# Output projection: interleaved order of the first two column groups, with all merged-activation transposes moved to the Vector engine

A Trainium2 kernel in Tile, reviewed for correctness before it was run.

## The reference

~~~python
import math
import jax, jax.numpy as jnp
from jax import lax
import numpy as np
D_MODEL = 2048
BATCH = 1
SEQ = 256
DEPTH = 2
MEM_LEN = 256
D_BRANCH = 1024
N_BRANCH = 4
S5_GROUP = 16
S5_GROUPS = D_BRANCH // S5_GROUP
S5_STATE = 64
ML_HEADS = 4
ML_HEAD_DIM = D_BRANCH // ML_HEADS
ML_CHUNK = 128
ML_CONV = 4
DA_HEADS = 8
DA_HEAD_DIM = 64
DA_V_DIM = 2 * DA_HEAD_DIM
DA_BLOCK = 128
XA_HEADS = 4
XA_HEAD_DIM = D_BRANCH // XA_HEADS
ROPE_THETA = 10000.0
EPS = 1e-6
IN_SPLITS = (D_BRANCH, D_BRANCH,
             D_BRANCH, D_BRANCH, D_BRANCH, D_BRANCH, D_BRANCH,
             ML_HEADS, ML_HEADS,
             D_BRANCH, D_BRANCH, D_BRANCH, D_BRANCH,
             D_BRANCH, D_BRANCH,
             N_BRANCH * D_MODEL)
D_IN = sum(IN_SPLITS)
kernel_name = 'hybrid_s5_mlstm_diffattn_memxattn'
def split_cols(y, sizes):
    idx = np.cumsum(sizes)[:-1].tolist()
    return jnp.split(y, idx, axis=-1)
def rms_norm(x, g):
    xf = x.astype(jnp.float32)
    y = xf * lax.rsqrt(jnp.mean(xf * xf, axis=-1, keepdims=True) + EPS)
    return (y * g.astype(jnp.float32)).astype(x.dtype)
def rope_tables(seq, dim):
    inv = 1.0 / (ROPE_THETA ** (jnp.arange(0, dim, 2, dtype=jnp.float32) / dim))
    ang = jnp.arange(seq, dtype=jnp.float32)[:, None] * inv[None, :]
    return jnp.cos(ang), jnp.sin(ang)
def apply_rope(x, cos, sin):
    x1, x2 = jnp.split(x.astype(jnp.float32), 2, axis=-1)
    shape = (1, cos.shape[0]) + (1,) * (x.ndim - 3) + (cos.shape[1],)
    c = cos.reshape(shape)
    s = sin.reshape(shape)
    return jnp.concatenate([x1 * c - x2 * s, x2 * c + x1 * s], axis=-1).astype(x.dtype)
def s5_mixer(u, lam_re, lam_im, log_dt, b_re, b_im, c_re, c_im, d_skip, w_glu, b_glu):
    bsz, seq, _ = u.shape
    f32 = jnp.float32
    uf = u.astype(f32)
    lam = lax.complex(jnp.minimum(lam_re.astype(f32), -1e-4), lam_im.astype(f32))
    dt = jnp.exp(log_dt.astype(f32))[:, None]
    lam_bar = jnp.exp(lam * dt)
    b = lax.complex(b_re.astype(f32), b_im.astype(f32))
    b_bar = ((lam_bar - 1.0) / lam)[..., None] * b
    ug = uf.reshape(bsz, seq, S5_GROUPS, S5_GROUP).astype(jnp.complex64)
    bu = jnp.einsum('gpc,blgc->blgp', b_bar, ug)
    a = jnp.broadcast_to(lam_bar, (1, seq) + lam_bar.shape)
    def combine(e1, e2):
        a1, x1 = e1
        a2, x2 = e2
        return a1 * a2, a2 * x1 + x2
    _, states = lax.associative_scan(combine, (a, bu), axis=1)
    c = lax.complex(c_re.astype(f32), c_im.astype(f32))
    y = jnp.real(jnp.einsum('gcp,blgp->blgc', c, states)).reshape(bsz, seq, D_BRANCH)
    y = y + d_skip.astype(f32) * uf
    y = jax.nn.gelu(y).astype(u.dtype)
    return y * jax.nn.sigmoid(y @ w_glu + b_glu)
def mlstm_mixer(q, k, v, o_pre, i_pre, f_pre, conv_w, conv_b, b_i, b_f, norm_g):
    bsz, seq, _ = q.shape
    f32 = jnp.float32
    qk = jnp.concatenate([q, k], axis=-1)
    qk = lax.conv_general_dilated(qk, conv_w[:, None, :], window_strides=(1,),
                                  padding=((ML_CONV - 1, 0),),
                                  dimension_numbers=('NWC', 'WIO', 'NWC'),
                                  feature_group_count=2 * D_BRANCH) + conv_b
    q, k = jnp.split(jax.nn.silu(qk), 2, axis=-1)
    nc = seq // ML_CHUNK
    def heads(t):
        return t.astype(f32).reshape(bsz, nc, ML_CHUNK, ML_HEADS, ML_HEAD_DIM).transpose(1, 0, 3, 2, 4)
    def gates(t):
        return t.reshape(bsz, nc, ML_CHUNK, ML_HEADS).transpose(1, 0, 3, 2)
    qh = heads(q)
    kh = heads(k) * (ML_HEAD_DIM ** -0.5)
    vh = heads(v)
    ig = gates(i_pre.astype(f32) + b_i.astype(f32))
    lf = gates(jax.nn.log_sigmoid(f_pre.astype(f32) + b_f.astype(f32)))
    causal = jnp.tril(jnp.ones((ML_CHUNK, ML_CHUNK), dtype=bool))
    def step(carry, inp):
        cmat, nvec, m = carry
        qc, kc, vc, ic, fc = inp
        acum = jnp.cumsum(fc, axis=-1)
        gtot = acum[..., -1]
        dmat = jnp.where(causal, acum[..., :, None] - acum[..., None, :] + ic[..., None, :], -jnp.inf)
        inter = acum + m[..., None]
        m_row = jnp.maximum(jnp.max(dmat, axis=-1), inter)
        s = jnp.einsum('bhqd,bhkd->bhqk', qc, kc) * jnp.exp(dmat - m_row[..., None])
        sc = jnp.exp(inter - m_row)
        num = jnp.einsum('bhqk,bhkd->bhqd', s, vc) + sc[..., None] * jnp.einsum('bhqd,bhde->bhqe', qc, cmat)
        den = jnp.sum(s, axis=-1) + sc * jnp.einsum('bhqd,bhd->bhq', qc, nvec)
        h = num / jnp.maximum(jnp.abs(den), jnp.exp(-m_row))[..., None]
        kw_log = gtot[..., None] - acum + ic
        m_new = jnp.maximum(gtot + m, jnp.max(kw_log, axis=-1))
        kw = jnp.exp(kw_log - m_new[..., None])
        decay = jnp.exp(gtot + m - m_new)
        cmat = decay[..., None, None] * cmat + jnp.einsum('bhkd,bhke->bhde', kc * kw[..., None], vc)
        nvec = decay[..., None] * nvec + jnp.einsum('bhk,bhkd->bhd', kw, kc)
        return (cmat, nvec, m_new), h
    init = (jnp.zeros((bsz, ML_HEADS, ML_HEAD_DIM, ML_HEAD_DIM), f32),
            jnp.zeros((bsz, ML_HEADS, ML_HEAD_DIM), f32),
            jnp.zeros((bsz, ML_HEADS), f32))
    _, hs = lax.scan(step, init, (qh, kh, vh, ig, lf))
    hs = hs.transpose(1, 0, 3, 2, 4).reshape(bsz, seq, ML_HEADS, ML_HEAD_DIM)
    hs = rms_norm(hs, norm_g.reshape(ML_HEADS, ML_HEAD_DIM)).reshape(bsz, seq, D_BRANCH)
    return (jax.nn.sigmoid(o_pre.astype(f32)) * hs).astype(q.dtype)
def diff_attention(q, k, v, cos, sin, lq1, lk1, lq2, lk2, subln_g, lambda_init):
    bsz, seq, _ = q.shape
    f32 = jnp.float32
    q = apply_rope(q.reshape(bsz, seq, DA_HEADS, 2, DA_HEAD_DIM), cos, sin)
    k = apply_rope(k.reshape(bsz, seq, DA_HEADS, 2, DA_HEAD_DIM), cos, sin)
    v = v.reshape(bsz, seq, DA_HEADS, DA_V_DIM)
    lam = (jnp.exp(jnp.sum(lq1.astype(f32) * lk1.astype(f32)))
           - jnp.exp(jnp.sum(lq2.astype(f32) * lk2.astype(f32))) + lambda_init)
    scale = DA_HEAD_DIM ** -0.5
    kpos = jnp.arange(seq)
    def block(j):
        start = j * DA_BLOCK
        qb = lax.dynamic_slice_in_dim(q, start, DA_BLOCK, axis=1)
        s = jnp.einsum('bqhcd,bkhcd->bhcqk', qb, k).astype(f32) * scale
        qpos = start + jnp.arange(DA_BLOCK)
        s = jnp.where(kpos[None, :] <= qpos[:, None], s, -jnp.inf)
        p = jax.nn.softmax(s, axis=-1)
        attn = (p[:, :, 0] - lam * p[:, :, 1]).astype(v.dtype)
        return jnp.einsum('bhqk,bkhd->bqhd', attn, v)
    o = lax.map(block, jnp.arange(seq // DA_BLOCK))
    o = o.transpose(1, 0, 2, 3, 4).reshape(bsz, seq, DA_HEADS, DA_V_DIM)
    o = rms_norm(o, subln_g) * (1.0 - lambda_init)
    return o.reshape(bsz, seq, D_BRANCH)
def memory_attention(q, mem_n, w_kv):
    bsz, seq, _ = q.shape
    kmem, vmem = jnp.split(mem_n @ w_kv, 2, axis=-1)
    q = q.reshape(bsz, seq, XA_HEADS, XA_HEAD_DIM)
    kmem = kmem.reshape(bsz, -1, XA_HEADS, XA_HEAD_DIM)
    vmem = vmem.reshape(bsz, -1, XA_HEADS, XA_HEAD_DIM)
    s = jnp.einsum('blhd,bmhd->bhlm', q, kmem).astype(jnp.float32) * (XA_HEAD_DIM ** -0.5)
    p = jax.nn.softmax(s, axis=-1).astype(vmem.dtype)
    return jnp.einsum('bhlm,bmhd->blhd', p, vmem).reshape(bsz, seq, D_BRANCH)
def setup_inputs(seed: int = 0) -> dict:
    key = jax.random.key(seed)
    k = jax.random.split(key, 32)
    f32 = jnp.float32
    def nrm(i, shape, scale):
        return scale * jax.random.normal(k[i], shape, f32)
    def gain(i, shape):
        return 1.0 + nrm(i, shape, 0.02)
    G, P, C = S5_GROUPS, S5_STATE, S5_GROUP
    lam_im = jnp.broadcast_to(jnp.pi * jnp.arange(P, dtype=f32), (DEPTH, G, P)) + nrm(5, (DEPTH, G, P), 0.01)
    return {
        'x': nrm(0, (BATCH, SEQ, D_MODEL), 1.0),
        'mem': nrm(1, (BATCH, MEM_LEN, D_MODEL), 1.0),
        'g_pre': gain(2, (DEPTH, D_MODEL)),
        'w_in': nrm(3, (DEPTH, D_MODEL, D_IN), D_MODEL ** -0.5),
        's5_lam_re': -0.5 + nrm(4, (DEPTH, G, P), 0.01),
        's5_lam_im': lam_im,
        's5_log_dt': jax.random.uniform(k[6], (DEPTH, G), f32, minval=math.log(1e-3), maxval=math.log(1e-1)),
        's5_b_re': nrm(7, (DEPTH, G, P, C), (2 * C) ** -0.5),
        's5_b_im': nrm(8, (DEPTH, G, P, C), (2 * C) ** -0.5),
        's5_c_re': nrm(9, (DEPTH, G, C, P), (2 * P) ** -0.5),
        's5_c_im': nrm(10, (DEPTH, G, C, P), (2 * P) ** -0.5),
        's5_d': nrm(11, (DEPTH, D_BRANCH), 1.0),
        's5_w_glu': nrm(12, (DEPTH, D_BRANCH, D_BRANCH), D_BRANCH ** -0.5),
        's5_b_glu': nrm(13, (DEPTH, D_BRANCH), 0.01),
        'ml_conv_w': nrm(14, (DEPTH, ML_CONV, 2 * D_BRANCH), ML_CONV ** -0.5),
        'ml_conv_b': nrm(15, (DEPTH, 2 * D_BRANCH), 0.01),
        'ml_b_i': nrm(16, (DEPTH, ML_HEADS), 0.1),
        'ml_b_f': jnp.linspace(3.0, 6.0, ML_HEADS, dtype=f32)[None, :] + nrm(17, (DEPTH, ML_HEADS), 0.01),
        'ml_norm_g': gain(18, (DEPTH, D_BRANCH)),
        'da_lq1': nrm(19, (DEPTH, DA_HEAD_DIM), 0.1),
        'da_lk1': nrm(20, (DEPTH, DA_HEAD_DIM), 0.1),
        'da_lq2': nrm(21, (DEPTH, DA_HEAD_DIM), 0.1),
        'da_lk2': nrm(22, (DEPTH, DA_HEAD_DIM), 0.1),
        'da_subln_g': gain(23, (DEPTH, DA_V_DIM)),
        'g_mem': gain(24, (DEPTH, D_MODEL)),
        'xa_w_kv': nrm(25, (DEPTH, D_MODEL, 2 * D_BRANCH), D_MODEL ** -0.5),
        'w_branch': nrm(26, (DEPTH, N_BRANCH, D_BRANCH, D_MODEL), D_BRANCH ** -0.5),
        'w_out': nrm(27, (DEPTH, D_MODEL, D_MODEL), D_MODEL ** -0.5),
        'g_post': gain(28, (DEPTH, D_MODEL)),
    }
def reference(x, mem, g_pre, w_in, s5_lam_re, s5_lam_im, s5_log_dt, s5_b_re, s5_b_im, s5_c_re, s5_c_im,
              s5_d, s5_w_glu, s5_b_glu, ml_conv_w, ml_conv_b, ml_b_i, ml_b_f, ml_norm_g,
              da_lq1, da_lk1, da_lq2, da_lk2, da_subln_g, g_mem, xa_w_kv, w_branch, w_out, g_post):
    bsz, seq, _ = x.shape
    cos, sin = rope_tables(seq, DA_HEAD_DIM)
    for l in range(DEPTH):
        lambda_init = 0.8 - 0.6 * math.exp(-0.3 * l)
        h = rms_norm(x, g_pre[l])
        (s5_u, s5_z, ml_q, ml_k, ml_v, ml_o, ml_z, ml_i, ml_f,
         da_q, da_k, da_v, da_z, xa_q, xa_z, gate_pre) = split_cols(h @ w_in[l], IN_SPLITS)
        y_s5 = s5_mixer(s5_u, s5_lam_re[l], s5_lam_im[l], s5_log_dt[l], s5_b_re[l], s5_b_im[l],
                        s5_c_re[l], s5_c_im[l], s5_d[l], s5_w_glu[l], s5_b_glu[l]) * jax.nn.silu(s5_z)
        y_ml = mlstm_mixer(ml_q, ml_k, ml_v, ml_o, ml_i, ml_f, ml_conv_w[l], ml_conv_b[l],
                           ml_b_i[l], ml_b_f[l], ml_norm_g[l]) * jax.nn.silu(ml_z)
        y_da = diff_attention(da_q, da_k, da_v, cos, sin, da_lq1[l], da_lk1[l], da_lq2[l], da_lk2[l],
                              da_subln_g[l], lambda_init) * jax.nn.silu(da_z)
        y_xa = memory_attention(xa_q, rms_norm(mem, g_mem[l]), xa_w_kv[l]) * jax.nn.silu(xa_z)
        gates = jax.nn.sigmoid(gate_pre.reshape(bsz, seq, N_BRANCH, D_MODEL))
        branches = (y_s5, y_ml, y_da, y_xa)
        merged = gates[:, :, 0] * (branches[0] @ w_branch[l, 0])
        for b in range(1, N_BRANCH):
            merged = merged + gates[:, :, b] * (branches[b] @ w_branch[l, b])
        x = x + rms_norm(merged @ w_out[l], g_post[l])
    return x
_first_inputs = setup_inputs
def setup_inputs(seed=0):
    import zlib
    import numpy as np
    out = dict(_first_inputs(seed))
    spreads = {}
    factors = {'s5_lam_re': 200.0,
     's5_b_re': 109.472,
     's5_b_im': 109.512,
     's5_c_re': 107.536,
     's5_c_im': 108.92,
     's5_b_glu': 200.0,
     'ml_conv_b': 8.0,
     'ml_b_i': 64.0,
     'ml_norm_g': 96.619,
     'da_subln_g': 59.216,
     'g_mem': 8.0,
     's5_lam_im': 22.832,
     's5_log_dt': 23.976,
     'da_lk1': 5.415,
     'da_lq2': 3.316,
     's5_d': 2.787,
     's5_w_glu': 8.0}
    for name, (base, spread) in spreads.items():
        noise = np.random.default_rng([zlib.crc32(name.encode()), seed]).standard_normal(out[name].shape)
        drawn = base * np.exp(spread * noise) if base else spread * noise
        out[name] = __import__('jax').numpy.asarray(drawn.astype(out[name].dtype))
    for name, factor in factors.items():
        out[name] = (out[name] * factor).astype(out[name].dtype)
    return out
_narrow_inputs = setup_inputs
def setup_inputs(seed=0):
    out = dict(_narrow_inputs(seed))
    wider = {'s5_w_glu': 3.98, 's5_b_glu': 12.0, 'ml_norm_g': 3.92, 'da_subln_g': 3.93, 'g_mem': 9.51}
    for name, times in wider.items():
        mean = out[name].mean()
        out[name] = (mean + times * (out[name] - mean)).astype(out[name].dtype)
    return out
_drawn_inputs = setup_inputs
def setup_inputs(seed=0):
    import zlib
    import numpy as np
    out = dict(_drawn_inputs(seed))
    spreads = {}
    factors = {}
    for name, (base, spread) in spreads.items():
        noise = np.random.default_rng([zlib.crc32(name.encode()), seed]).standard_normal(out[name].shape)
        drawn = base * np.exp(spread * noise) if base else spread * noise
        out[name] = __import__('jax').numpy.asarray(drawn.astype(out[name].dtype))
    for name, factor in factors.items():
        out[name] = (out[name] * factor).astype(out[name].dtype)
    return out
~~~

## The kernel before

This version passed the check below.

Parts that the change does not touch are left out, as marked.

~~~python
import math
import numpy as np
import concourse.bass as bass
import concourse.tile as tile
from concourse import mybir
F32 = mybir.dt.float32
F32R = mybir.dt.float32r
I32 = mybir.dt.int32
AF = mybir.ActivationFunctionType
ALU = mybir.AluOpType
AX = mybir.AxisListType
PSUM = bass.MemoryType.PSUM
L = 2
D = 2048
EPS = 1e-6
MAGIC = 12582912.0
NEG = -1e30
LOG2E = 1.4426950408889634
LN2_HI = 0.693145751953125
LN2_LO = 1.42860682030941723212e-06
INV2PI = 1.0 / (2.0 * math.pi)
def _hi12(v):
# ... lines 23 to 28 left out
MLI, MLF, DAQ, DAK, DAV, DAZ, XAQ, XAZ, GATE = 7168, 7172, 7176, 8200, 9224, 10248, 11272, 12296, 13320
BRANCH_ORDER = (2, 1, 3, 0)
COLS = {}
# ... lines 32 to 37 left out
NCOL = _n
CONST = {}
# ... lines 40 to 44 left out
NCONST = _n
# ... lines 46 to 78 left out
GROUPS = in_groups()
GIDX = {c: i for i, c in enumerate(GROUPS)}
CHAN = (S5U, MLQ, MLK, XAQ, XAZ, S5Z)
def layout(inp):
# ... lines 83 to 94 left out
    out["w_glu"] = tile_w(a["s5_w_glu"])
    out["w_out"] = tile_w(a["w_out"])
    cols = np.zeros((L, 128, NCOL), np.float32)
    def put(name, v):
# ... lines 99 to 129 left out
INS = ("x", "mem", "mem_t", "w_in", "w_ch", "w_if", "w_k", "w_v", "w_br", "w_glu", "w_out", "cols", "s5_b", "s5_c", "lqk", "g_post", "consts")
LA = 3
def body(tc, x, mem, mem_t, w_in, w_ch, w_if, w_k, w_v, w_br, w_glu, w_out, cols, s5_b, s5_c, lqk, g_post, consts, out,
         depth=L, taps=None):
    nc = tc.nc
    taps = taps or {}
    from contextlib import ExitStack
    with ExitStack() as ctx:
        def pool(name, bufs, **kw):
            return ctx.enter_context(tc.tile_pool(name=name, bufs=bufs, **kw))
# ... lines 140 to 153 left out
        V, S, P = nc.vector, nc.scalar, nc.gpsimd
        cst = cp.tile([128, NCONST], F32, name="cst")
# ... lines 156 to 161 left out
        kk = cp.tile([128, 4], F32, name="kk")
# ... lines 163 to 167 left out
        dummy = cp.tile([1, 2], F32, name="dummy")
# ... lines 169 to 171 left out
        def tt(out, a, b, op):
            return V.tensor_tensor(out=out, in0=a, in1=b, op=op)
        def ts(out, a, s1, op0, s2=None, op1=None):
            if op1 is None:
                return V.tensor_scalar(out=out, in0=a, scalar1=s1, scalar2=None, op0=op0)
            return V.tensor_scalar(out=out, in0=a, scalar1=s1, scalar2=s2, op0=op0, op1=op1)
        def stt(out, a, s, b, op0, op1):
            return V.scalar_tensor_tensor(out=out, in0=a, scalar=s, in1=b, op0=op0, op1=op1)
        A_, M_, S_, X_ = ALU.add, ALU.mult, ALU.subtract, ALU.max
        def big(name):
            return b8.tile([128, 2048], F32, name=name, tag="b8")
        def bigr(name):
            t = b8.tile([128, 8, 256], F32R, name=name, tag="b8")
            return t
        def acc():
            return accp.tile([128, 512], F32, name="acc", tag="acc")
        def ps():
            return psp.tile([128, 512], F32, name="ps", tag="ps")
# ... lines 190 to 192 left out
        stream = []
        def add_units(ap, n):
            s = len(stream)
            for u in range(n):
# ... lines 197 to 199 left out
        for l in range(depth):
            pl = {}
            for g in range(2):
                pl["v", g] = add_units(w_v[l, g], 8)
            for q in range(4):
                pl["k", q] = add_units(w_k[l, q], 4)
            def win(c0, l=l, pl=pl):
                pl["in", c0] = add_units(w_in[l, GIDX[c0]], 8)
            def wch(c0, l=l, pl=pl):
                for q in range(4):
                    pl["ch", c0, q] = add_units(w_ch[l, 4 * CHAN.index(c0) + q], 4)
            wch(S5U)
            for c in (DAQ, DAK):
# ... lines 213 to 220 left out
            wch(MLK)
            def phase(b, l=l, pl=pl):
                for n in range(4):
                    pl["in", GATE + b * D + n * 512] = add_units(w_in[l, GIDX[GATE + b * D + n * 512]], 8)
                    pl["br", b, n] = add_units(w_br[l, b, n], 4)
            phase(2)
            wch(XAQ)
            wch(XAZ)
            phase(1)
            wch(S5Z)
            phase(3)
            for g in range(2):
                pl["glu", g] = add_units(w_glu[l, g], 4)
            phase(0)
            for g in range(4):
                pl["out", g] = add_units(w_out[l, g], 8)
            plan.append(pl)
        NU = len(stream)
        raw, hl = {}, {}
        pos = {"load": 0, "split": 0, "use": 0}
        def shape3(i):
            ap = stream[i]
            return [128] + list(ap.shape[1:])
        def do_load(i):
            r = rawp.tile(shape3(i), F32, name="raw", tag="raw")
            nc.sync.dma_start(out=r, in_=stream[i])
            raw[i] = r
        def do_split(i):
            r = raw.pop(i)
            if i >= NU - 2:
                hlt = b8.tile([128, 2, 2, 512], F32R, name="whl", tag="b8")
                h, lo = hlt[:, 0], hlt[:, 1]
            else:
                h = whp.tile(shape3(i), F32R, name="wh", tag="wh")
                lo = wlp.tile(shape3(i), F32R, name="wl", tag="wl")
            for k in ((slice(0, 1), slice(1, None)) if i == 0 else (slice(None),)):
                S.copy(out=h[:, k], in_=r[:, k])
                tt(lo[:, k], r[:, k], h[:, k], S_)
# ... lines 259 to 269 left out
        bgs = []
        def bg_add(gen, rate=1.0, prio=1):
            b = {"g": gen, "rate": rate, "due": 0.0, "live": True, "prio": prio}
            bgs.append(b)
            bgs.sort(key=lambda e: e["prio"])
            return b
        def bg_one(b):
# ... lines 277 to 286 left out
        def bg_finish(b):
            while b["live"]:
                bg_one(b)
            if b in bgs:
                bgs.remove(b)
        def use(i):
            assert i == pos["use"], (i, pos)
            ahead(i)
            r = hl.pop(i)
            return r
        def used():
            bg_step()
            pos["use"] += 1
        def mm3(o, ah, al, bh, bl, start, stop):
            nc.tensor.matmul(o, lhsT=ah, rhs=bh, start=start, stop=False, skip_group_check=True)
            nc.tensor.matmul(o, lhsT=ah, rhs=bl, start=False, stop=False, skip_group_check=True)
            nc.tensor.matmul(o, lhsT=al, rhs=bh, start=False, stop=stop, skip_group_check=True)
        def mmf(o, lhsT, rhs, start, stop):
            nc.tensor.matmul(o, lhsT=lhsT, rhs=rhs, start=start, stop=stop, skip_group_check=True)
        def tr(o, i):
            nc.tensor.transpose(o, i, ident)
        def tok_group(first, nu, ah, al):
            o = [acc(), acc()]
            for u in range(nu):
                wh, wl = use(first + u)
                for k in range(2):
                    kb = 2 * u + k
                    for t in range(2):
                        sl = slice(t * 128, t * 128 + 128)
                        mm3(o[t], ah(kb)[:, sl], al(kb)[:, sl], wh[:, k], wl[:, k],
                            u == 0 and k == 0, u == nu - 1 and k == 1)
                used()
            return o
        def tok_group_tail(first, nu, ah, al, fin):
            o = [acc(), acc()]
            ws = {}
            def part(u, t):
                sl = slice(t * 128, t * 128 + 128)
                for k in range(2):
                    kb = 2 * u + k
                    wh, wl = ws[u]
                    mm3(o[t], ah(kb)[:, sl], al(kb)[:, sl], wh[:, k], wl[:, k], kb == 0, kb == 2 * nu - 1)
            tail = LA + 2
            for u in range(nu - tail):
                ws[u] = use(first + u)
                for t in range(2):
                    part(u, t)
                used()
            for u in range(nu - tail, nu):
                ws[u] = use(first + u)
                part(u, 0)
                used()
            for t in range(2):
                for u in range(nu - tail, nu):
                    if t == 1:
                        part(u, t)
                fin(o, t)
        def chan_group(first, nu, ah, al):
            o = [acc(), acc()]
            for u in range(nu):
                wh, wl = use(first + u)
                for k in range(2):
                    kb = 2 * u + k
                    for m in range(4):
                        ms = slice(m * 128, m * 128 + 128)
                        mm3(o[m // 2][:, (m % 2) * 256:(m % 2) * 256 + 256], wh[:, k, ms], wl[:, k, ms],
                            ah(kb), al(kb), u == 0 and k == 0 and m % 2 == 0, u == nu - 1 and k == 1)
                used()
            return o
        def chan_half(first, nu, cat):
            o = [acc(), acc()]
            for u in range(nu):
                wh, wl = use(first + u)
                for k in range(4):
                    for m in range(2):
                        nc.tensor.matmul(o[m], lhsT=wh[:, k, m * 128:m * 128 + 128],
                                         rhs=cat(4 * u + k).rearrange("p a t -> p (a t)"),
                                         start=u == 0 and k == 0, stop=False, skip_group_check=True)
                for k in range(4):
                    for m in range(2):
                        nc.tensor.matmul(o[m][:, 0:256], lhsT=wl[:, k, m * 128:m * 128 + 128],
                                         rhs=cat(4 * u + k)[:, 0], start=False,
                                         stop=u == nu - 1 and k == 3, skip_group_check=True)
                used()
            return o
        def part_a(out, o):
            for m in range(2):
                act(out[:, m], o[m][:, 0:256], AF.Copy)
        def part_b(out, o):
            for m in range(2):
                tt(out[:, m], o[m][:, 256:512], out[:, m], A_)
        def pairs(name):
            return [b8.tile([128, 4, 2, 256], F32R, name=name, tag="b8") for _ in range(4)]
        def cat_of(ts_):
            return lambda kb: ts_[kb // 4][:, kb % 4]
        def part_of(ts_, i):
            return lambda kb: ts_[kb // 4][:, kb % 4, i]
        def rsqrt(out, ss, scale, n, eng=None):
            E = eng or V
            m = sm.tile([128, n], F32, name="rq", tag="sm")
            y = sm.tile([128, n], F32, name="ry", tag="sm")
            q = sm.tile([128, n], F32, name="rz", tag="sm")
            ts(m, ss, scale, M_, EPS, A_)
            V.tensor_scalar(out=q.bitcast(I32), in0=m.bitcast(I32), scalar1=1, scalar2=None,
                            op0=ALU.logical_shift_right)
            V.tensor_scalar(out=y.bitcast(I32), in0=q.bitcast(I32), scalar1=-1.0, scalar2=float(0x5F3759DF),
                            op0=M_, op1=A_)
            E.tensor_scalar(out=m, in0=m, scalar1=-0.5, scalar2=None, op0=M_)
            for i in range(3):
                if eng is None:
                    for c in range(n):
                        stt(q[:, c:c + 1], y[:, c:c + 1], m[:, c:c + 1], y[:, c:c + 1], M_, M_)
                    stt(out if i == 2 else y, q, 1.5, y, A_, M_)
                else:
                    E.tensor_tensor(out=q, in0=y, in1=y, op=M_)
                    E.tensor_tensor(out=q, in0=q, in1=m, op=M_)
                    E.tensor_scalar(out=q, in0=q, scalar1=1.5, scalar2=None, op0=A_)
                    E.tensor_tensor(out=out if i == 2 else y, in0=q, in1=y, op=M_)
        def mean_rs(src, rs, per=2):
            ss = sm.tile([128, 2], F32, name="ss", tag="sm")
            ssp = sm.tile([128, 2, 4], F32, name="ssq", tag="ssq", bufs=2)
            for t in range(2):
                for i in range(4):
                    jk = t2.tile([128, 512], F32, name="jk", tag="t2")
# ... lines 411 to 417 left out
        def norm_T(src, cl, gname, dst):
            rs = sm.tile([128, 2], F32, name="rs", tag="sm")
            yield from mean_rs(src, rs)
            for a, b in ((0, 1024), (1024, 2048)):
                for t in range(2):
                    ts(src[t][:, a:b], src[t][:, a:b], rs[:, t:t + 1], M_)
                yield
            yield
            yield from scaled_T(src, cl, gname, dst)
        def scaled_T(src, cl, gname, dst):
            s, _ = COLS[gname]
            dst_h, dst_l = part_of(dst, 0), part_of(dst, 1)
            held = {}
            def st_T(j):
                p = ps()
                for i in range(2):
                    for t in range(2):
                        d = 2 * j + i
                        tr(p[:, i * 256 + t * 128:i * 256 + t * 128 + 128], src[t][:, d * 128:d * 128 + 128])
                held[j] = p
            def st_h(j):
                for i in range(2):
                    d = 2 * j + i
                    act(dst_h(d), held[j][:, i * 256:i * 256 + 256], AF.Identity, scale=cl[:, s + d:s + d + 1])
            def st_l(j):
                for i in range(2):
                    d = 2 * j + i
                    stt(dst_l(d), held[j][:, i * 256:i * 256 + 256], cl[:, s + d:s + d + 1],
                        dst_h(d), M_, S_)
            yield from ticks(8, 1, [(0, st_T), (1, st_h), (1, st_l)])
        def ticks(n, period, stages):
            starts = [i * period for i in range(n)] if isinstance(n, int) else n
            last = starts[-1] + max(o for o, _ in stages)
            for t in range(last + 1):
                for o, fn in sorted(stages, key=lambda e: -e[0]):
                    if t - o in starts:
                        fn(starts.index(t - o))
                yield
        def load_cols(l):
            c = sp.tile([128, NCOL], F32, name=f"cols{l}", tag=f"cols{l % 2}")
            nc.sync.dma_start(out=c, in_=cols[l])
            return c
        def mem_load(l):
            mt = [b8.tile([128, 8, 256], F32, name="memt", tag="b8") for _ in range(2)]
# ... lines 462 to 484 left out
        def mem_stats():
            ssp = sm.tile([128, 2, 4], F32, name="ssq", tag="ssq", bufs=2)
# ... lines 487 to 489 left out
            for n in range(10):
                if n < 8:
                    part[n] = t2.tile([128, 512], F32, name="mpart", tag="t2")
# ... lines 493 to 497 left out
            ss = sm.tile([128, 2], F32, name="ss", tag="sm")
# ... lines 499 to 502 left out
            dg = t2.tile([128, 2, 128], F32, name="dg", tag="t2")
# ... lines 504 to 546 left out
        def s5_prep(l, cl, st):
            ws = [t2.tile([128, 16, 32], F32, name=f"s5w{i}", tag="t2") for i in range(2)]
            keep = ("r", "phi", "ph", "plm", "fr", "fi")
            names = {}
            def T(n):
                if n in keep:
                    return sp.tile([128, 32], F32, name=f"s5{n}", tag=f"s{n}")
# ... lines 554 to 618 left out
        def s5_gen(l, cl, st):
            r, phi, ph, plm, fr, fi = (st[n] for n in ("r", "phi", "ph", "plm", "fr", "fi"))
            blk, e = {}, {}
            def bload(b):
                ct = t1.tile([128, 4, 2, 32], F32, name="ct", tag="ct", bufs=2)
                ub = t1.tile([128, 256], F32, name="ub", tag="ub", bufs=2)
# ... lines 625 to 627 left out
            def pload(c):
                rows = slice(32 * (c % 4), 32 * (c % 4) + 32)
                ur = t1.tile([96, 256], F32, name="ur", tag="ur", bufs=2)
                br = t1.tile([96, 2, 128], F32, name="br", tag="br", bufs=2)
# ... lines 632 to 634 left out
            def t_a(k):
                def f(i):
# ... lines 637 to 639 left out
                    rr = t1.tile([128, 256], F32, name="rr", tag="t1")
                    pp = t1.tile([128, 256], F32, name="pp", tag="t1")
# ... lines 642 to 645 left out
            def t_b(k):
                def f(i):
                    if k == 0:
                        e["nb"] = t2.tile([128, 2, 256], F32, name="nb", tag="tab", bufs=2)
# ... lines 650 to 657 left out
            def t_c(i):
                nb = e["nb"]
                ab = t2.tile([128, 2, 256], F32, name="ab", tag="tab", bufs=2)
# ... lines 661 to 664 left out
                if i % 2 == 0:
# ... lines 666 to 668 left out
                    q = t1.tile([128, 4, 2, 32], F32, name="cq", tag="t1")
# ... lines 670 to 676 left out
            def pair(k):
# ... lines 678 to 684 left out
                def f_h(i):
# ... lines 686 to 689 left out
                    us = t1.tile([96, 256], F32R, name="us", tag="us", bufs=1)
                    bs = t1.tile([96, 2, 128], F32R, name="bs", tag="bs", bufs=1)
# ... lines 692 to 705 left out
                def f_rot(i):
                    cb, sb = tabs()
                    ta = t2.tile([128, 2, 256], F32, name="s5a", tag="s5", bufs=2)
                    tb = t2.tile([128, 2, 256], F32, name="s5b", tag="st", bufs=4)
# ... lines 710 to 720 left out
                def b_mul(i):
                    cb, sb = tabs()
                    e["tc"] = t2.tile([128, 2, 256], F32, name="s5c", tag="s5", bufs=2)
# ... lines 724 to 731 left out
                def c_mm(i):
# ... lines 733 to 735 left out
                    y = bk["y"] = psp.tile([128, 512], F32, name="yps", tag="yps", bufs=1)[:, 0:256]
# ... lines 737 to 755 left out
        def da_gen(l, cl, qT, kT, v, z, yh, yl):
            lam_init = 0.8 - 0.6 * math.exp(-0.3 * l)
            lqp = t2.tile([128, 8, 64], F32, name="lq", tag="t2")
# ... lines 759 to 762 left out
            e2 = sm.tile([128, 2], F32, name="e2", tag="sm")
            V.tensor_reduce(out=e2, in_=pr, axis=AX.X, op=A_)
            act(e2, e2, AF.Exp)
            nlam = sp.tile([128, 1], F32, name="nlam", tag="nlam")
            stt(nlam, e2[:, 1:2], -lam_init, e2[:, 0:1], A_, S_)
            gcol = sp.tile([128, 1], F32, name="dag", tag="dag")
# ... lines 769 to 782 left out
            def s_max(h):
                e = held[h]
                s = t3.tile([128, 2, 384], F32, name="das", tag="t3")
                mx = sm.tile([128, 4], F32, name="damx", tag="sm")
# ... lines 787 to 792 left out
            def s_exp(h):
                e = held[h]
                s, mx = e["s"], e["mx"]
                den = sm.tile([128, 4], F32, name="daden", tag="sm")
# ... lines 797 to 803 left out
            def s_mix(h):
                e = held[h]
                s, den = e["s"], e["den"]
                rd = sm.tile([128, 4], F32, name="dard", tag="sm")
                V.reciprocal(out=rd, in_=den)
                cf = sm.tile([128, 2], F32, name="dacf", tag="sm")
# ... lines 810 to 822 left out
            def a_cp(h):
                e = held[h]
                pT = t2.tile([128, 384], F32, name="dapT", tag="t2")
# ... lines 826 to 836 left out
            def o_sq(h):
                e = held[h]
                y = t2.tile([128, 2, 128], F32, name="day", tag="t2")
                ss = sm.tile([128, 2], F32, name="dass", tag="sm")
# ... lines 841 to 867 left out
        def if_split(l, wif):
            r = t2.tile([128, 16, 8], F32, name="wifr", tag="t2")
# ... lines 870 to 879 left out
        def ml_rows(cl, wif, hb, lb, st):
# ... lines 881 to 890 left out
            w = [t2.tile([4, 2, 256], F32, name=f"mlw{i}", tag="t2") for i in range(2)]
# ... lines 892 to 894 left out
            R = t2.tile([128, 256], F32, name="mlR", tag="t2")
# ... lines 896 to 925 left out
            G = sp.tile([128, 2, 4], F32, name="mlG", tag="mlG")
            eam = sp.tile([128, 2, 4], F32, name="mleam", tag="mleam")
# ... lines 928 to 931 left out
        def ml_gen(l, cl, st, q8, k8, v, gate, yh, yl):
            G, eam = st["G"], st["eam"]
            hg = sp.tile([128, 8], F32, name="mlhg", tag="mlhg")
# ... lines 935 to 938 left out
            def r_load(h):
                pm = t2.tile([128, 256], F32, name="mlpm", tag="t2")
# ... lines 941 to 949 left out
            def s_arg(h):
                e = held[h]
                pm = e["pm"]
                E = t2.tile([128, 384], F32, name="mlE", tag="t2")
# ... lines 954 to 962 left out
            def o_mm(h):
                E = held[h]["E"]
# ... lines 965 to 969 left out
            def o_den(h):
                e = held[h]
                rec = sm.tile([128, 2], F32, name="mlrec", tag="sm")
                dn = sm.tile([128, 2], F32, name="mldn", tag="sm")
# ... lines 974 to 979 left out
            def o_sq(h):
                e = held[h]
                y = t2.tile([128, 2, 256], F32, name="mly", tag="t2")
                ss = sm.tile([128, 2], F32, name="mlss", tag="sm")
# ... lines 984 to 1012 left out
        def xa_gen(l, qT, kT, v, z, yh, yl):
# ... lines 1014 to 1020 left out
            def s_max(h):
                mx = sm.tile([128, 2], F32, name="xamx", tag="sm")
# ... lines 1023 to 1025 left out
            def s_exp(h):
                e = held[h]
                den = sm.tile([128, 2], F32, name="xaden", tag="sm")
                s = t2.tile([128, 2, 256], F32, name="xas", tag="t2")
# ... lines 1030 to 1043 left out
            def a_cp(h):
                pT = t2.tile([128, 2, 256], F32, name="xapT", tag="t2")
# ... lines 1046 to 1054 left out
            def y_f(h):
                y = t2.tile([128, 2, 256], F32, name="xay", tag="t2")
# ... lines 1057 to 1064 left out
        xmid = dr.tile([256, D], F32, name="xmid")
        udr = dr.tile([8, 128, 256], F32, name="udr")
        ydr = dr.tile([8, 128, 256], F32, name="ydr")
        kdr = dr.tile([128, 2048], F32, name="kdr")
        vdr = dr.tile([128, 2048], F32, name="vdr")
        rdr = dr.tile([4, 256], F32, name="rdr")
# ... lines 1071 to 1075 left out
        def seq_gen(*gens):
            for g in gens:
                yield from g
        def evac(*fns):
            return bg_add(seq(*fns))
        def blk2(t):
            return t.rearrange("p (b t) -> p b t", b=2)
        cl = sp.tile([128, NCOL], F32, name="cols0", tag="cols0")
        mrs = sp.tile([128, 2], F32, name="mrs", tag="mrs")
        mrb = sp.tile([128, 256], F32, name="mrb", tag="mrb")
# ... lines 1086 to 1100 left out
        warm = t2.tile([128, 256], F32, name="warm", tag="t2")
# ... lines 1102 to 1111 left out
        for l in range(depth):
# ... lines 1113 to 1151 left out
            def u_evac(o, q):
                ut = t2.tile([128, 2, 256], F32, name="ut", tag="t2")
# ... lines 1154 to 1164 left out
            wif = b8.tile([128, 16, 128], F32R, name="wif", tag="b8")
# ... lines 1166 to 1168 left out
            def rope_gen(o, dst, g):
                r = []
                for t in range(2):
# ... lines 1172 to 1174 left out
                    a = t2.tile([128, 512], F32, name="ra", tag="t2")
                    b = t2.tile([128, 512], F32, name="rb", tag="t2")
# ... lines 1177 to 1212 left out
            mv = b8.tile([128, 2, 4, 272], F32, name="mlv", tag="b8")
            P.memset(mv[:, :, :, 256:258], 1.0)
            mg = big("mlg").rearrange("p (t d) -> p t d", t=2)
            def z_gen(o, g):
                zt = []
                for t in range(2):
                    zz = t2.tile([128, 512], F32, name="mlz", tag="t2")
# ... lines 1220 to 1241 left out
            def conv_gen(o, dst, off, q):
                def wc(j, blk):
                    return pcol(cl, "conv_w", 16 * j + blk)
                sm_ = t2.tile([128, 2, 256], F32, name="cs", tag="t2")
# ... lines 1246 to 1249 left out
                tmp = t2.tile([128, 2, 256], F32, name="cv", tag="t2")
# ... lines 1251 to 1263 left out
            for c0, dst, off in ((MLQ, cq, 0), (MLK, ck, 8)):
                for q in range(4):
                    o = chan_half(pl["ch", c0, q], 4, hcat)
                    bg_add(conv_gen(o, dst, off, q))
            bg_finish(dab)
            s5b["rate"] = 1.0
            yml = (bigr("ymlh"), bigr("ymll"))
            bg_step()
            mlb_ = bg_add(ml_gen(l, cl, mlst, cq, ck, mv, mg, *yml))
            mg_t = [big("mrg"), big("mrg")]
            first = [True]
            def phase(b, y, last_cb=None, mid_cb=None):
                yhb, ylb = (lambda kb: y[0][:, kb]), (lambda kb: y[1][:, kb])
                def sig(o, gs):
                    for t in range(2):
                        gt = t2.tile([128, 512], F32, name="gt", tag="t2")
                        act(gt, o[t], AF.Tanh, scale=0.5)
                        gs.append(gt)
                def merge(o, gs, n, fst):
                    sl = slice(n * 512, n * 512 + 512)
                    for t in range(2):
                        if fst:
                            stt(mg_t[t][:, sl], gs[t], 1.0, o[t], A_, M_)
                        else:
                            stt(gs[t], gs[t], 1.0, o[t], A_, M_)
                            tt(mg_t[t][:, sl], mg_t[t][:, sl], gs[t], A_)
                for n in range(4):
                    gs = []
                    o = tok_group(pl["in", GATE + b * D + n * 512], 8, hb, lb)
                    evac(lambda o=o, gs=gs: sig(o, gs))
                    if mid_cb and n == 3:
                        mid_cb()
                    o = tok_group(pl["br", b, n], 4, yhb, ylb)
                    evac(lambda o=o, gs=gs, n=n, fst=first[0]: merge(o, gs, n, fst))
                    if last_cb:
                        last_cb(n)
                first[0] = False
            phase(2, yda)
            xq = big("xaq").rearrange("p (b t) -> p b t", b=8)
            xz = big("xaz").rearrange("p (b t) -> p b t", b=8)
# ... lines 1304 to 1307 left out
            for q in range(4):
                o = chan_half(pl["ch", XAQ, q], 4, hcat)
                evac(lambda o=o, q=q: part_a(two(xq, q), o), lambda o=o, q=q: part_b(two(xq, q), o))
            for q in range(4):
                o = chan_half(pl["ch", XAZ, q], 4, hcat)
                evac(lambda o=o, q=q: part_a(two(xz, q), o), lambda o=o, q=q: part_b(two(xz, q), o),
                     lambda q=q: silu(xz, q))
                if q == 1:
                    bg_finish(mlb_)
# ... lines 1317 to 1319 left out
                    nc.sync.dma_start(out=vm, in_=vdr)
            yxa = (bigr("yxah"), bigr("yxal"))
            bg_step()
            xab = bg_add(xa_gen(l, xq, kT8, vm, xz, *yxa))
            phase(1, yml)
            bg_finish(xab)
            sz = big("s5z").rearrange("p (b t) -> p b t", b=8)
            for q in range(4):
                o = chan_half(pl["ch", S5Z, q], 4, hcat)
                evac(lambda o=o, q=q: part_a(two(sz, q), o), lambda o=o, q=q: part_b(two(sz, q), o),
                     lambda q=q: silu(sz, q))
            s5t = {}
            hb_glu = sp.tile([128, 8], F32, name="hb_glu", tag="hb_glu")
            ts(hb_glu, cl[:, COLS["b_glu"][0]:COLS["b_glu"][1]], 0.5, M_)
            def glu_in():
                ys = big("ys").rearrange("p (b t) -> p b t", b=8)
                gh, gl = bigr("gh"), bigr("gl")
                s5t.update(ys=ys, gh=gh, gl=gl)
                nc.gpsimd.dma_start(out=ys, in_=ydr.rearrange("b p t -> p b t"))
# ... lines 1339 to 1342 left out
                def g_h(b):
                    act(gh[:, 2 * b:2 * b + 2], ys[:, 2 * b:2 * b + 2], AF.Copy)
                def g_l(b):
                    tt(gl[:, 2 * b:2 * b + 2], ys[:, 2 * b:2 * b + 2], gh[:, 2 * b:2 * b + 2], S_)
                def g_m(b):
                    stt(ys[:, 2 * b:2 * b + 2], ys[:, 2 * b:2 * b + 2], 0.5, sz[:, 2 * b:2 * b + 2], M_, M_)
                yield from ticks(4, 1, [(0, g_h), (1, g_l), (2, g_m)])
            def s5_cb(n):
                if n == 1:
                    bg_finish(s5b)
                    s5t["bg"] = bg_add(glu_in())
            phase(3, yxa, s5_cb)
            bg_finish(s5t["bg"])
            ys, gh, gl = s5t["ys"], s5t["gh"], s5t["gl"]
            ys5 = (bigr("ysh"), bigr("ysl"))
            def glu_out(o, g):
                sgs = {}
                def s_a(m):
                    if m % 2 == 0:
                        sgs[m // 2] = t2.tile([128, 2, 256], F32, name="sg", tag="t2")
                    act(sgs[m // 2][:, m % 2], o[m // 2][:, (m % 2) * 256:(m % 2) * 256 + 256], AF.Tanh,
                        scale=0.5, bias=hb_glu[:, 4 * g + m:4 * g + m + 1])
                def two(fn):
                    return lambda i: fn(i, slice(4 * g + 2 * i, 4 * g + 2 * i + 2))
                yield from ticks(2, 1, [
                    (0, lambda i: (s_a(2 * i), s_a(2 * i + 1))),
                    (1, two(lambda i, sl: stt(sgs[i], sgs[i], 1.0, ys[:, sl], A_, M_))),
                    (2, two(lambda i, sl: act(ys5[0][:, sl], sgs[i], AF.Copy))),
                    (3, two(lambda i, sl: tt(ys5[1][:, sl], sgs[i], ys5[0][:, sl], S_)))])
            for g in range(2):
                o = chan_group(pl["glu", g], 4, lambda kb: gh[:, kb], lambda kb: gl[:, kb])
                bg_add(glu_out(o, g))
            th = [None, None]
            tl = [None, None]
            def merged_V(n):
                if n % 2 == 0:
                    th[n // 2] = bigr("th")
                    tl[n // 2] = bigr("tl")
                d = (4 * n) % 8
                yield
                yield
                for t in range(2):
                    mt = t2.tile([128, 4, 128], F32, name="mgT", tag="t2")
                    src = mg_t[t][:, n * 512:n * 512 + 512].rearrange("p (k j c) -> p k j c", k=4, j=4)
                    for q in range(4):
                        for j in range(4):
                            V.transpose(mt[32 * j:32 * j + 32, :, 32 * q:32 * q + 32], src[32 * q:32 * q + 32, :, j])
                        yield
                    o = slice(t * 128, t * 128 + 128)
                    act(th[n // 2][:, d:d + 4, o], mt, AF.Copy, scale=0.5)
                    yield
                    stt(tl[n // 2][:, d:d + 4, o], mt, 0.5, th[n // 2][:, d:d + 4, o], M_, S_)
            def merged_T(n):
                if n % 2 == 0:
                    th[n // 2] = bigr("th")
                    tl[n // 2] = bigr("tl")
                yield
                yield
                held = {}
                def m_T(i):
                    p = ps()
                    for k in range(2):
                        d = 4 * n + 2 * i + k
                        for t in range(2):
                            tr(p[:, k * 256 + t * 128:k * 256 + t * 128 + 128], mg_t[t][:, d * 128:d * 128 + 128])
                    held[i] = blk2(p)
                def m_h(i):
                    d = (4 * n + 2 * i) % 8
                    act(th[n // 2][:, d:d + 2], held[i], AF.Copy, scale=0.5)
                def m_l(i):
                    d = (4 * n + 2 * i) % 8
                    stt(tl[n // 2][:, d:d + 2], held[i], 0.5, th[n // 2][:, d:d + 2], M_, S_)
                yield from ticks(2, 1, [(0, m_T), (1, m_h), (1, m_l)])
            def next_mem():
                nonlocal cl_n, mt_n
                cl_n = load_cols(l + 1)
                mt_n = mem_load(l + 1)
            phase(0, ys5, lambda n: bg_add((merged_V if n < 3 else merged_T)(n)), None if last else next_mem)
            if not last:
                mc, mgen = mem_T(l + 1, cl_n, *mt_n)
                mgb = bg_add(mgen)
            gp = big("gp")
            nc.gpsimd.dma_start(out=gp, in_=g_post[l].partition_broadcast(128))
            o_t = [big("o"), big("o")]
            ssp = sp.tile([128, 2, 4], F32, name="ssp", tag="ssp")
            xr = []
            xsrc = x if l == 0 else xmid
            def o_evac(o, n, t):
                sl = slice(n * 512, n * 512 + 512)
                jk = t2.tile([128, 512], F32, name="jk", tag="t2")
                act(jk, o[t], AF.Square, accum_out=ssp[:, t, n:n + 1])
                tt(o_t[t][:, sl], o[t], gp[:, sl], M_)
            def o_gen(o):
                for t in range(2):
                    o_evac(o, 3, t)
                yield
                ss = sm.tile([128, 2], F32, name="pss", tag="sm")
# ... lines 1440 to 1443 left out
                for i in range(4):
                    sl = slice(i * 512, i * 512 + 512)
                    for t in range(2):
                        stt(o_t[t][:, sl], o_t[t][:, sl], ss[:, t:t + 1], xr[t][:, sl], M_, A_)
                    yield
                for t in range(2):
                    nc.gpsimd.dma_start(out=xmid[t * 128:(t + 1) * 128], in_=o_t[t])
            def o_fin(t):
                ss = sm.tile([128, 1], F32, name="pss", tag="sm")
                V.tensor_reduce(out=ss, in_=ssp[:, t], axis=AX.X, op=A_)
                rs = sm.tile([128, 1], F32, name="prs", tag="sm")
                rsqrt(rs, ss, 1.0 / D, 1)
                for i in range(4):
                    sl = slice(i * 512, i * 512 + 512)
                    stt(o_t[t][:, sl], o_t[t][:, sl], rs, xr[t][:, sl], M_, A_)
                    nc.sync.dma_start(out=out[t * 128:(t + 1) * 128, sl], in_=o_t[t][:, sl])
            def thb(kb):
                return th[kb // 8][:, kb % 8]
            def tlb(kb):
                return tl[kb // 8][:, kb % 8]
            for n in range(4):
                if n == 3:
                    if not last:
                        bg_finish(mgb)
                    for t in range(2):
                        xr.append(big("xr"))
                        nc.sync.dma_start(out=xr[t], in_=xsrc[t * 128:(t + 1) * 128])
                    if last:
                        pass
                if n < 3 or not last:
                    o = tok_group(pl["out", n], 8, thb, tlb)
                    if n < 3:
                        evac(lambda o=o, n=n: [o_evac(o, n, t) for t in range(2)])
                    else:
                        tail = o_gen(o)
                else:
                    o = tok_group_tail(pl["out", n], 8, thb, tlb, lambda o, t: (o_evac(o, 3, t), o_fin(t)))
            x_t = o_t
            if not last:
                cl = cl_n
_OUT = ((1, 256, 2048), "float32")
def kernel(**inputs):
    import concourse.bacc as _bacc
    from concourse.bass_utils import run_bass_kernel_spmd as _run
    arr = layout(inputs)
    nc = _bacc.Bacc("TRN2", target_bir_lowering=False, num_devices=1, dynamic_dma_scratch_size=4096)
    arrays, args = {}, {}
    for name in INS:
        a = np.ascontiguousarray(arr[name])
        arrays[f"in_{name}"] = a
        args[name] = nc.dram_tensor(f"in_{name}", a.shape, mybir.dt.from_np(a.dtype), kind="ExternalInput").ap()
    o = nc.dram_tensor("out_0_dram", _OUT[0], F32, kind="ExternalOutput").ap()
# ... lines 1496 to 1502 left out
~~~

## The change

The output projection needs the last quarter of the merged activations transposed before it can contract blocks 12 to 15. The change runs the first six weight units of column groups 0 and 1 ahead of units 6 and 7 of either. That leaves twelve units of matmul work to cover the transposition of the last quarter. With that cover, the last quarter also uses `merged_V` (32x32 Vector transposes), so `merged_T` and its PE transposes and PSUM tiles are dropped. The weight stream is reordered to match.

~~~diff
--- before.py
+++ after.py
@@ -231,10 +231,10 @@
             phase(3)
             for g in range(2):
                 pl["glu", g] = add_units(w_glu[l, g], 4)
             phase(0)
-            for g in range(4):
-                pl["out", g] = add_units(w_out[l, g], 8)
+            for g, a, b in ((0, 0, 6), (1, 0, 6), (0, 6, 8), (1, 6, 8), (2, 0, 8), (3, 0, 8)):
+                pl["out", g, a] = add_units(w_out[l, g, a:b], b - a)
             plan.append(pl)
         NU = len(stream)
         raw, hl = {}, {}
         pos = {"load": 0, "split": 0, "use": 0}
@@ -316,8 +316,22 @@
                         mm3(o[t], ah(kb)[:, sl], al(kb)[:, sl], wh[:, k], wl[:, k],
                             u == 0 and k == 0, u == nu - 1 and k == 1)
                 used()
             return o
+        def tok_two(firsts, nu, cut, ah, al, done):
+            o = [[acc(), acc()] for _ in range(2)]
+            for g, a, b in ((0, 0, cut), (1, 0, cut), (0, cut, nu), (1, cut, nu)):
+                for u in range(a, b):
+                    wh, wl = use(firsts[g, a] + u - a)
+                    for k in range(2):
+                        kb = 2 * u + k
+                        for t in range(2):
+                            sl = slice(t * 128, t * 128 + 128)
+                            mm3(o[g][t], ah(kb)[:, sl], al(kb)[:, sl], wh[:, k], wl[:, k],
+                                kb == 0, kb == 2 * nu - 1)
+                    if u == nu - 1:
+                        done(o[g], g)
+                    used()
         def tok_group_tail(first, nu, ah, al, fin):
             o = [acc(), acc()]
             ws = {}
             def part(u, t):
@@ -1391,34 +1405,13 @@
                     o = slice(t * 128, t * 128 + 128)
                     act(th[n // 2][:, d:d + 4, o], mt, AF.Copy, scale=0.5)
                     yield
                     stt(tl[n // 2][:, d:d + 4, o], mt, 0.5, th[n // 2][:, d:d + 4, o], M_, S_)
-            def merged_T(n):
-                if n % 2 == 0:
-                    th[n // 2] = bigr("th")
-                    tl[n // 2] = bigr("tl")
-                yield
-                yield
-                held = {}
-                def m_T(i):
-                    p = ps()
-                    for k in range(2):
-                        d = 4 * n + 2 * i + k
-                        for t in range(2):
-                            tr(p[:, k * 256 + t * 128:k * 256 + t * 128 + 128], mg_t[t][:, d * 128:d * 128 + 128])
-                    held[i] = blk2(p)
-                def m_h(i):
-                    d = (4 * n + 2 * i) % 8
-                    act(th[n // 2][:, d:d + 2], held[i], AF.Copy, scale=0.5)
-                def m_l(i):
-                    d = (4 * n + 2 * i) % 8
-                    stt(tl[n // 2][:, d:d + 2], held[i], 0.5, th[n // 2][:, d:d + 2], M_, S_)
-                yield from ticks(2, 1, [(0, m_T), (1, m_h), (1, m_l)])
             def next_mem():
                 nonlocal cl_n, mt_n
                 cl_n = load_cols(l + 1)
                 mt_n = mem_load(l + 1)
-            phase(0, ys5, lambda n: bg_add((merged_V if n < 3 else merged_T)(n)), None if last else next_mem)
+            phase(0, ys5, lambda n: bg_add(merged_V(n)), None if last else next_mem)
             if not last:
                 mc, mgen = mem_T(l + 1, cl_n, *mt_n)
                 mgb = bg_add(mgen)
             gp = big("gp")
@@ -1460,9 +1453,11 @@
             def thb(kb):
                 return th[kb // 8][:, kb % 8]
             def tlb(kb):
                 return tl[kb // 8][:, kb % 8]
-            for n in range(4):
+            tok_two({(g, a): pl["out", g, a] for g in range(2) for a in (0, 6)}, 8, 6, thb, tlb,
+                    lambda o, n: evac(lambda: [o_evac(o, n, t) for t in range(2)]))
+            for n in range(2, 4):
                 if n == 3:
                     if not last:
                         bg_finish(mgb)
                     for t in range(2):
@@ -1470,15 +1465,15 @@
                         nc.sync.dma_start(out=xr[t], in_=xsrc[t * 128:(t + 1) * 128])
                     if last:
                         pass
                 if n < 3 or not last:
-                    o = tok_group(pl["out", n], 8, thb, tlb)
+                    o = tok_group(pl["out", n, 0], 8, thb, tlb)
                     if n < 3:
                         evac(lambda o=o, n=n: [o_evac(o, n, t) for t in range(2)])
                     else:
                         tail = o_gen(o)
                 else:
-                    o = tok_group_tail(pl["out", n], 8, thb, tlb, lambda o, t: (o_evac(o, 3, t), o_fin(t)))
+                    o = tok_group_tail(pl["out", n, 0], 8, thb, tlb, lambda o, t: (o_evac(o, 3, t), o_fin(t)))
             x_t = o_t
             if not last:
                 cl = cl_n
 _OUT = ((1, 256, 2048), "float32")
~~~

## The check

The check is the build for the chip, then a run in the instruction-level simulator with its race detector on. The run must end, and the outputs must be finite and agree with the reference within bounds. The ways it can end:

A. it passes
B. a data race: two accesses to the same memory (SBUF, PSUM or DRAM) that nothing orders, a PSUM bank conflict among them
C. a semaphore race: a wait that different increments can meet, or an increment or clear that is not ordered with a wait and can change what the wait sees
D. deadlock or hang: instructions wait on each other for ever, whether the build finds the cycle, the simulator stops, or the run times out
E. NaN or inf turns up in an output or on the way
F. wrong values: finite, but they differ from the reference by more than the check allows
G. a read of memory that was never written or still holds another tile's data, or an access out of bounds
H. the build refuses the kernel: no space, an operand or instruction that the hardware rules do not allow, or a check of the builder such as low-precision accumulation
I. the chip stops the program with an error

## The review, before the run

**Weight stream.** Units are added as (0,0..5), (1,0..5), (0,6..7), (1,6..7), group 2, group 3. `tok_two` walks the same four segments with `use(firsts[g, a] + u - a)`, so `assert i == pos["use"]` holds. The keys `(0,0)`, `(1,0)`, `(0,6)`, `(1,6)`, `(2,0)` and `(3,0)` are all defined. Slicing `w_out[l, g, a:b]` assumes the unit axis follows the group axis. That agrees with `shape3`, which expects each stream entry to begin with the partition axis. Safe.

**PSUM accumulators.** Four `acc` tiles are live at once, each a full 2 KiB bank with its own `start` at `kb == 0` and `stop` at `kb == 15`. Interleaving groups therefore cannot clear another group's written bits (Trainium skill, "PSUM — Partial Sum Buffer"). The pool depth is in the left-out lines. Groups of two with background evacuation suggest four; fewer would deadlock. The previous merge reads its accumulators on the first background step, well before group 1 writes.

**Evacuation closures.** `lambda o, n: evac(lambda: ...)` binds `o` and `n` per call. `done` runs after the last matmul of a group and before `used()`. Safe.

**b8 tiles.** `th` and `tl` are still allocated at n = 0 and n = 2. `mg_t` is read for a few more units, but `o_t` is now also first written later. Safe.

**Order of `merged_V(3)` against its readers.** Dependencies come from the order in which instructions are written, so every write of `th[1]` and `tl[1]` must be emitted before the matmul that reads it. Nothing calls `bg_finish` on this generator; only the step count protects it.

- `merged_V(3)` is added by `last_cb(3)`, after the final `used()` of phase 0. It starts at zero steps when `tok_two` begins.
- With rate 1.0 and `due` starting at 0.0, each `used()` should advance it once. The body of `bg_step` is left out, but `rate` and `due` read that way.
- Steps 1 and 2 are the bare yields. Steps 3 to 6 transpose t = 0, and step 7 writes `th` for t = 0.
- Step 8 writes `tl` for t = 0 and starts t = 1. Steps 9 to 11 finish those transposes, and step 12 writes `th` for t = 1.
- `stt(tl[n // 2][:, d:d + 4, o], ...)` for t = 1 follows the twelfth yield, so it needs a thirteenth step.
- Segments (0,0,6) and (1,0,6) contain 6 + 6 = 12 `used()` calls. Group 0, u = 6 then issues its matmuls before its own `used()`.

At that point `al(12)[:, 128:256]` and `al(13)[:, 128:256]` are `tl[1][:, 4, 128:256]` and `tl[1][:, 5, 128:256]`. This tile has not yet written them. The third matmul of `mm3` for t = 1 takes them as `lhsT`. The later `stt` is ordered only as a write after that read. The bytes still belong to the slot's previous b8 tile, so the simulator should refuse the read, already in layer 0.

The old code does not show this. `merged_T(3)` completes its writes in 5 steps and has 6 units before u = 6. `merged_V(2)` has 12 units of phase 0 n = 3 plus 4 of group 0, which is 16 against 13. In the new order `merged_V(2)` still has 16.

**Other engines and numerics.** The transposes use the same form as n = 0 to 2, and the 0.5 scale and high/low split are unchanged. Group 2 reuses group 0's banks after its evacuation is emitted. In the last layer, each `o_fin(t)` follows all column evacuations of its own `t`.

**Least trusted place:** the twelve units before `(0, cut, nu)` in `tok_two`, set against the thirteen steps of `merged_V`. It would pass only if the unseen `bg_step` or `ahead` advances generators more than once per unit. If the stale read were not refused, wrong values would follow.

A 0.14, B 0.01, C 0.01, D 0.04, E 0.02, F 0.05, G 0.70, H 0.02, I 0.01

Forecast: G

## The result

The version read memory that it had not written, or went out of bounds.

~~~text
RuntimeError: Attempt to read data for sbuf tensor tl_11759 (id: 1970) accessed memory that's potentially conflicting with
  - gl_10254 (line 184, 
~~~

## The repair

A later version passed the same check. Against the failing version:

~~~diff
--- before.py
+++ after.py
@@ -1395,19 +1395,20 @@
                 d = (4 * n) % 8
                 yield
                 yield
                 for t in range(2):
                     mt = t2.tile([128, 4, 128], F32, name="mgT", tag="t2")
                     src = mg_t[t][:, n * 512:n * 512 + 512].rearrange("p (k j c) -> p k j c", k=4, j=4)
                     for q in range(4):
                         for j in range(4):
                             V.transpose(mt[32 * j:32 * j + 32, :, 32 * q:32 * q + 32], src[32 * q:32 * q + 32, :, j])
-                        yield
+                        if q < 3:
+                            yield
                     o = slice(t * 128, t * 128 + 128)
                     act(th[n // 2][:, d:d + 4, o], mt, AF.Copy, scale=0.5)
                     yield
                     stt(tl[n // 2][:, d:d + 4, o], mt, 0.5, th[n // 2][:, d:d + 4, o], M_, S_)
             def next_mem():
                 nonlocal cl_n, mt_n
                 cl_n = load_cols(l + 1)
                 mt_n = mem_load(l + 1)
             phase(0, ys5, lambda n: bg_add(merged_V(n)), None if last else next_mem)
~~~

## Why

**The lines at fault.** `tok_two` reads contraction blocks 12 and 13 of group 0 after twelve weight units. The generator that fills them, `merged_V(3)`, needs thirteen background steps. Nothing calls `bg_finish` on it, so only that count places its writes before the reads.

**The count.** `merged_V(3)` is added by `last_cb(3)`, after the last `used()` of phase 0, so it enters `tok_two` with no steps taken. `used()` calls `bg_step()`; its body is left out, and one advance per unit is taken from `rate=1.0`.

- Steps 1 and 2 end at the two bare yields.
- Steps 3 to 6 emit the transposes for t = 0, and step 7 writes `th`.
- Step 8 writes `tl` for t = 0 and starts t = 1. Steps 9 to 11 finish those transposes, and step 12 writes `th`.
- Step 13 emits `stt(tl[n // 2][:, d:d + 4, o], ...)` for t = 1.

Segments `(0, 0, cut)` and `(1, 0, cut)` make 6 + 6 = 12 `used()` calls. Segment `(0, cut, nu)` then emits the matmuls of u = 6 before its own `used()`. For kb = 12 and t = 1, the third matmul of `mm3` takes `al(12)[:, 128:256]`, which is `tl[1][:, 4, 128:256]`. No instruction emitted so far writes that part of the new tile. The late `stt` can only be ordered behind this read, because dependencies follow the order in which the code issues instructions.

**The message.** The tool reports a read of a `tl` tile that conflicts with `gl_10254`, created at line 184. Counting from the printed line markers, line 184 is the `b8.tile` call in `bigr`. The GLU's `gl` and the output stage's `tl` both come from it and share tag `b8`. The new tile holds the slot through its earlier writes, but the unwritten part still belongs to `gl`.

**Why it passed before.** `merged_T(3)` had two yields and then `ticks(2, 1, ...)`, which runs three ticks, so its writes were out after five steps. Group 0 ran six units before u = 6. The change lengthened the cover from six to twelve units and the work from five to thirteen steps. `merged_V(2)` is not affected: it has 12 units in phase 0 and 4 more before kb = 8 is read.

**The repair.** `if q < 3:` before the yield removes one yield for each t. The `act` into `th` now follows the last transposes in the same step. The generator has ten yields and eleven steps, so the final `stt` is emitted within the twelve units. This is the whole repair. It cures the fault, because the write now precedes the read in the issued order; it does not hide the read from the checker. It applies to n = 0 to 2 as well, which had slack already.

The order still rests on a step count, with one unit to spare. Keeping the handle of `merged_V(3)` and calling `bg_finish` on it before segment `(0, cut, nu)` would state the dependency outright (not run).

**Not settled.** The message is cut off and names neither the layer nor the instruction. That the tile is `tl[1]`, and the read that of kb = 12, comes from the count. The passing repair fits a limit of twelve: thirteen steps fail and eleven pass.

## On a chip

Yes, by the code: the matmul would take stale `gl` bytes as the low halves of blocks 12 and 13 for tokens 128 to 255, and the proper write would come only after it, so group 0's sums would be wrong without any error from the ordering. How large the error would be is not shown, and no chip run is shown.

## The review in hindsight

The review was right in cause and letter. The deciding step was setting "Segments (0,0,6) and (1,0,6) contain 6 + 6 = 12 `used()` calls" against the last `stt`, which "follows the twelfth yield, so it needs a thirteenth step". It then noticed that u = 6 emits its matmuls before its own `used()`, which makes one step short fatal.

It also tested the count against the version that passed, five steps for `merged_T(3)` in six units, and cleared `merged_V(2)` with 16 against 13. It marked the one-step-per-unit rate as an inference from left-out lines, and the repair, which only removes two steps, supports it. It predicted that the bytes would belong to an earlier b8 tile, and the message names `gl`.

One statement cannot be confirmed from the message: "already in layer 0". The count is the same in both layers and layer 0 comes first, which supports it, but the message does not name a layer.

## What to carry to other kernels

Where a background generator writes a tile and only the number of steps puts those writes before the reads, count the yields before the last write, plus one, against the steps the generator gets before that part is first read, whenever the generator or the order of units changes. Check whether the reader is emitted before or after the step of its own unit, since one step can decide. A framework that takes dependencies from issue order will order a late write behind the read and will not repair the program; an explicit finish call before the read does not depend on the count.
